# A change to a kernel

A Trainium2 kernel in Tile. Each change is traced through the code before it is run; then its result is given, and at the end why.

## The inputs

From the reference program:

~~~python
D_MODEL = 1024
BATCH = 1
SEQ = 512
DEPTH = 1
CHUNK = 64
D_MIX = D_MODEL
D_MLSTM = D_MIX // 2
N_MLSTM_HEADS = 4
DH_MLSTM = D_MLSTM // N_MLSTM_HEADS
CONV_W = 4
D_GMLP = D_MIX - D_MLSTM
N_GMLP_GROUPS = 8
DG_GMLP = D_GMLP // N_GMLP_GROUPS
GMLP_BLOCK = 128
D_IN = 4 * D_MLSTM + 2 * N_MLSTM_HEADS + 2 * D_GMLP
N_EXPERT_GROUPS = 4
EXPERTS_PER_GROUP = 8
N_EXPERTS = N_EXPERT_GROUPS * EXPERTS_PER_GROUP
TOP_K = 2
D_FF_EXPERT = 512
MOE_BLOCK = 128
EPS = 1e-6
DEPTH_2 = 2
N_MIXERS = 2
N_HGRN_LAYERS = (DEPTH_2 + 1) // 2
N_ATTN_LAYERS = DEPTH_2 // 2
HGRN_EXPAND = 128
HGRN_HEADS = D_MODEL // HGRN_EXPAND
HGRN_KEY_DIM = HGRN_EXPAND
HGRN_VAL_DIM = D_MODEL // HGRN_HEADS
HGRN_QK_WIDTH = HGRN_HEADS * HGRN_KEY_DIM
HGRN_V_WIDTH = HGRN_HEADS * HGRN_VAL_DIM
HGRN_IN_WIDTH = 2 * HGRN_QK_WIDTH + 2 * HGRN_V_WIDTH
HGRN_CHUNK = 64
ATTN_HEAD_DIM = 128
DILATED_GROUPS = ((128, 1), (512, 4), (2048, 16))
HEADS_PER_GROUP = 4
N_GROUPS = len(DILATED_GROUPS)
def setup_inputs(seed=0):
    out = dict(first_inputs(seed))
    for name, value in second_inputs(seed + 1).items():
        if name != "x":
            out[name + "_2"] = value
    return out
def setup_inputs(seed=0):
    import zlib
    import numpy as np
    out = dict(_drawn_inputs(seed))
    spreads = {}
    factors = {'b_igate': 64.0,
     'g_gmlp_v': 128.384,
     'b_spatial': 200.0,
     'b_router_group': 3.001,
     'b_router_expert': 3.042,
     'norm_mix_2': 3.174,
     'norm_ffn_2': 3.084,
     'hgrn_lb_logits_2': 2.816,
     'hgrn_out_norm_2': 4.092,
     'final_norm_2': 7.119}
    for name, (base, spread) in spreads.items():
        noise = np.random.default_rng([zlib.crc32(name.encode()), seed]).standard_normal(out[name].shape)
        drawn = base * np.exp(spread * noise) if base else spread * noise
        out[name] = __import__('jax').numpy.asarray(drawn.astype(out[name].dtype))
    for name, factor in factors.items():
        out[name] = (out[name] * factor).astype(out[name].dtype)
    return out
~~~

## The kernel

This version passes the check below. Parts that the changes do not touch are left out, as marked.

~~~python
from contextlib import ExitStack
import math
import numpy as np
import concourse.bass as bass
import concourse.tile as tile
from concourse import mybir
import concourse._compat as _compat
def _warn_once_fixed(msg, *args, **kwargs):
    pass
_compat.warn_once_per_call_stack = _warn_once_fixed
_compat.log.warn_once_per_call_stack = _warn_once_fixed
FT = mybir.dt.float32
FR = mybir.dt.float32r
BF = mybir.dt.bfloat16
I32 = mybir.dt.int32
AF = mybir.ActivationFunctionType
OP = mybir.AluOpType
AX = mybir.AxisListType
# ... lines 19 to 21 left out
MAGIC = float(0x5F3759DF)
def unit_list(ws):
    return [(w, u) for w in ws for u in range(2)]
class Kern:
    def __init__(s, tc, a):
        s.tc, s.nc, s.a = tc, tc.nc, a
        s.slot = 0
    def rsqrt(s, ss, scale, n, out=None):
        v, sm = s.nc.vector, s.small
        m = sm.tile([128, n], FT, name=f"rs_m{n}")
        v.tensor_scalar(m, ss, scale, EPS, op0=OP.mult, op1=OP.add)
        if out is None:
            y = sm.tile([128, n], FT, name=f"rs_y{n}")
        else:
            y = out
        v.tensor_scalar(y.bitcast(I32), m.bitcast(I32), -0.5, MAGIC, op0=OP.mult, op1=OP.add)
        v.tensor_scalar(m, m, -0.5, None, op0=OP.mult)
        t = sm.tile([128, n], FT, name=f"rs_t{n}")
        for _ in range(3):
            if n == 1:
                v.scalar_tensor_tensor(t, y, m, y, op0=OP.mult, op1=OP.mult)
            else:
                v.tensor_mul(t, y, y)
                v.tensor_mul(t, t, m)
            v.scalar_tensor_tensor(y, t, 1.5, y, op0=OP.add, op1=OP.mult)
        return y
    def evac_split(s, H, L, src, g=None):
        if g is None:
            s.nc.scalar.copy(H, src)
            s.nc.vector.tensor_sub(L, src, H.bitcast(FT))
        else:
            s.nc.scalar.activation(H, src, AF.Copy, scale=g)
            s.nc.vector.scalar_tensor_tensor(L, src, g, H.bitcast(FT), op0=OP.mult, op1=OP.subtract)
    def wload(s, src):
        tag = s.slots[s.slot % len(s.slots)]
        s.slot += 1
        if tag is None:
            w = []
            for i, nm in enumerate(("wH", "wL")):
                t = s.whl.tile([128, 1024], FR, name=nm)
                t = t.bitcast(FT)
                s.nc.sync.dma_start(t, src[:, i * 1024:(i + 1) * 1024])
# ... lines 64 to 67 left out
        s.nc.sync.dma_start(w, src)
        return w
    def wgain(s, src):
        pool, tag = s.slots[s.slot % len(s.slots)]
        s.slot += 1
        w = pool.tile([128, 2048], FT, name="raw", tag=tag, bufs=1)
        return s.row_bcast(w[:, 0:1024], src, 1024)
# ... lines 75 to 78 left out
    def wsplit(s, w, u, g=None):
        with s.tc.high_priority(offset=s.ahead):
            H = s.whl.tile([128, 1024], FR, name="wH")
            L = s.whl.tile([128, 1024], FR, name="wL")
            if g is None:
# ... lines 84 to 86 left out
                    s.evac_split(H[:, k * 512:(k + 1) * 512], L[:, k * 512:(k + 1) * 512],
                                 w[:, u * 1024 + k * 512:u * 1024 + (k + 1) * 512], g[:, k:k + 1])
        return H, L
    def split_x(s):
        H = s.xp.tile([128, 8, 512], FR, name="xH")
        L = s.xp.tile([128, 8, 512], FR, name="xL")
        return H, L
    def transpose_rows(s, h, i, x, halves=(0, 4)):
        nc = s.nc
        for k in halves:
            ps = s.ps.tile([128, 4, 128], FT, name="aux")
            for kk in range(4):
# ... lines 99 to 110 stand in the diff
            s.nc.tensor.transpose(ps[:, i], rc[:, i:i + 1].to_broadcast([128, 128]), s.ident)
        rb = pool.tile([128, 512], FT, name="rb")
        s.nc.scalar.copy(rb, ps.rearrange("p a b -> p (a b)"))
        return rb
    def norm_x(s, h):
        x = s.split_x()
        rc = s.small.tile([128, 4], FT, name="rc", bufs=2)
        with s.tc.high_priority(offset=400):
            for i in range(4):
                s.transpose_rows(h, i, x)
        for i in range(4):
            s.row_scales(h, rc, i)
        return x, rc
    def col(s, pool, src, n, name):
        t = pool.tile([128, n], FT, name=name)
        s.nc.scalar.dma_start(t, src)
        return t
    def dense(s, units, act, token_major, ks=None, blocks=False, g=None, order=None, pre=None):
        nc = s.nc
        out = []
        for _ in range(4):
            o = s.pm.tile([128, 512], FT, name="mm")
# ... lines 133 to 136 left out
        def split(ui):
            if ui not in W:
                w, u = units[ui]
                W[ui] = s.wsplit(w, u, None if g is None else g[:, 2 * ui:2 * ui + 2])
            return W[ui]
        seen = [0] * 4
        for k, j in order or [(k, j) for k in range(n) for j in range(4)]:
            H, L = split(k // 2)
            ka = k if ks is None else ks[k]
            c = (k % 2) * 512
            if token_major:
                js = j if blocks else slice(j * 128, (j + 1) * 128)
# ... lines 149 to 154 left out
            for p, (l, r) in enumerate(ops):
# ... lines 156 to 158 left out
    def add_h(s, h, i, n, o, rc=None):
        hs = h[:, i, n * 512:(n + 1) * 512]
        with s.tc.high_priority(offset=s.evac):
            if rc is None:
                s.nc.vector.tensor_add(hs, o, hs)
            else:
                s.nc.vector.scalar_tensor_tensor(hs, o, rc[:, i:i + 1], hs, op0=OP.mult, op1=OP.add)
    def out_rows(s, h, w, act, k0=0, rc=None):
# ... lines 167 to 169 left out
        for i in range(4):
            js = slice(i * 128, (i + 1) * 128)
            for n in range(2):
                o = s.pm.tile([128, 512], FT, name="mm")
                H, L = W[n]
                for k in range(2):
                    ws = slice(k * 512, (k + 1) * 512)
                    for p, (l, r) in enumerate(((aH, H), (aH, L), (aL, H))):
                        nc.tensor.matmul(o, l[:, k0 + k, js], r[:, ws], start=(k == 0 and p == 0), stop=(k == 1 and p == 2))
                s.add_h(h, i, n, o, rc)
    def out_half(s, h, n, w, act, ks, rc=None, tiles=False):
        order = [(k, i) for i in range(4) for k in range(4)] if tiles else None
# ... lines 182 to 193 stand in the diff
    def bcast(s, pool, src, n, tag="big", bufs=3):
        t = pool.tile([128, n], FT, name="bc", tag=tag, bufs=bufs)
        return s.row_bcast(t, src, n)
def mixer(s, h, later):
    nc, a, tc = s.nc, s.a, s.tc
    v = nc.vector
    cst = s.mx
    x = s.split_x()
    Wv = []
    for i in range(4):
        nc.sync.dma_start(h[:, i], a["x"][i * 128:(i + 1) * 128])
# ... lines 205 to 207 left out
    rc = s.small.tile([128, 4], FT, name="rc", bufs=2)
    for i in range(4):
        s.transpose_rows(h, i, x)
    for i in range(4):
        s.row_scales(h, rc, i)
# ... lines 213 to 225 left out
    sel = cst.tile([36, 4, 128], FR, name="sel")
    nc.gpsimd.dma_start(sel, a["sel36"])
    nc.gpsimd.affine_select(wsp, wsp, pattern=[[0, 8], [1, 128]], compare_op=OP.is_ge, fill=0.0, base=0,
# ... lines 229 to 232 left out
    o = s.dense(unit_list(Wv), x, True, g=g1, order=first)
    for i in range(4):
        nc.scalar.activation(va[:, i, :, 0:128], o[i].rearrange("p (h d) -> p h d", h=4), AF.Copy, scale=rc[:, i:i + 1])
    rb = s.spread(rc, cst)
# ... lines 237 to 239 left out
    for c in range(2):
        o = s.dense(unit_list([s.wload(a["w_in"][2 * c + 2 + i]) for i in range(2)]), x, False, g=g1)
        for j in range(4):
# ... lines 243 to 246 left out
            v.tensor_scalar(acc, xq[:, 3:515], cv[:, f, 3:4], None, op0=OP.mult)
            for i in range(3):
                v.scalar_tensor_tensor(acc, xq[:, i:i + 512], cv[:, f, i:i + 1], acc, op0=OP.mult, op1=OP.add)
            nc.scalar.activation(qk[:, f], acc, AF.Silu)
    later()
    wH = s.whl.tile([128, 8, 128], FR, name="wH")
    wL = s.whl.tile([128, 8, 128], FR, name="wL")
    for k in range(8):
        s.evac_split(wH[:, k], wL[:, k], wif[:, k], g1[:, k:k + 1])
    gp = s.pm.tile([128, 512], FT, name="mm")
    for k in range(8):
        for p, (l, r) in enumerate(((wH, x[0]), (wH, x[1]), (wL, x[0]))):
# ... lines 259 to 261 left out
    for b, dst in ((0, ir), (1, lf)):
        v.tensor_mul(dst, gp[32 * b:32 * b + 4], rb[32 * b:32 * b + 4])
        v.tensor_scalar(dst, dst, bif[0:4, b:b + 1], None, op0=OP.add)
    ab = s.wk.tile([4, 512], FT, name="row")
    v.tensor_scalar(ab, lf, 0.0, None, op0=OP.min)
    t = s.wk.tile([4, 512], FT, name="row")
    v.scalar_tensor_tensor(t, ab, 2.0, lf, op0=OP.mult, op1=OP.subtract)
# ... lines 269 to 272 left out
    v.tensor_tensor_scan(M, lf, ir, 0.0, op0=OP.add, op1=OP.max)
    ones = s.wk.tile([4, 512], FT, name="row")
# ... lines 275 to 277 left out
    for J in range(4):
        n = 512 - 128 * J
        r = s.wk.tile([4, 512], FT, name="rowA", tag="row")[:, :n]
        v.tensor_tensor_scan(r, ones[:, :n], lf[:, 128 * J:], 0.0, op0=OP.mult, op1=OP.add)
# ... lines 282 to 284 left out
        rs = cst.tile([36, n], FR, name=f"rowA{J}")
# ... lines 286 to 293 left out
    so = cst.tile([128, 4, 512], FT, name="so")
    o = s.dense(unit_list([s.wload(a["w_in"][6 + i]) for i in range(2)]), x, True, g=g1)
    for i in range(4):
        nc.scalar.activation(so[:, i], o[i], AF.Sigmoid, scale=rc[:, i:i + 1])
    z = so.rearrange("p i (h d) -> p i h d", h=4)
    nq = cst.tile([128, 4, 4], FT, name="nq")
    for hd in range(4):
        PT = []
        for J in range(4):
# ... lines 303 to 307 left out
            E = s.wk.tile([128, 512], FT, name="t2")
            nc.scalar.activation(E[:, :n], R[:, :n], AF.Exp, bias=colB[:, J, hd:hd + 1])
            nc.gpsimd.affine_select(E[:, 0:128], E[:, 0:128], pattern=[[1, 128]], compare_op=OP.is_ge, fill=0.0,
                                    base=0, channel_multiplier=-1)
            pt = s.wk.tile([128, n], FT, name=f"pt{J}")
            v.scalar_tensor_tensor(pt, S[:, :n], 128.0 ** -0.5, E[:, :n], op0=OP.mult, op1=OP.mult)
# ... lines 314 to 325 left out
    for i in range(4):
        nc.scalar.activation(vg[:, i], o[i], AF.Gelu_apprx_tanh, scale=rc[:, i:i + 1])
        sq = s.wk.tile([128, 512], FT, name="t2")
        nc.scalar.activation(sq, vg[:, i], AF.Square, accum_out=vss[:, i:i + 1])
    vr = s.rsqrt(vss, 1.0 / 512, 4)
    for i in range(4):
        v.scalar_tensor_tensor(vg[:, i], vg[:, i], vr[:, i:i + 1], gv, op0=OP.mult, op1=OP.mult)
    u = cst.tile([128, 4, 512], FT, name="u")
    o = s.dense(unit_list([s.wload(a["w_in"][10 + i]) for i in range(2)]), x, True, g=g1)
    for i in range(4):
        nc.scalar.activation(u[:, i], o[i], AF.Gelu_apprx_tanh, scale=rc[:, i:i + 1])
    aq = cst.tile([128, 4, 4], FT, name="aq")
    v.tensor_scalar(aq, nq, -1.0, None, op0=OP.mult)
# ... lines 339 to 342 left out
    zz = so
    for i in range(4):
        sq = s.wk.tile([128, 512], FT, name="t2")
        nc.scalar.activation(sq, zz[:, i], AF.Square)
        v.tensor_reduce(zss[:, i], sq.rearrange("p (g c) -> p g c", g=4), axis=AX.X, op=OP.add)
    v.tensor_mul(zss, zss, aq)
    v.tensor_mul(zss, zss, aq)
    zr = s.rsqrt(zss.rearrange("p a b -> p (a b)"), 1.0 / 128, 16)
    v.tensor_mul(zr, zr, aq.rearrange("p a b -> p (a b)"))
    for i in range(4):
        v.tensor_mul(z[:, i], z[:, i], zr[:, 4 * i:4 * i + 4, None].to_broadcast([128, 4, 128]))
    for g in range(8):
        gs = slice(g * 64, (g + 1) * 64)
        mx = s.ps.tile([128, 4, 64], FT, name="aux")
        nc.tensor.matmul(mx, wsp[:, g], vg[:, :, gs], start=True, stop=True)
        v.scalar_tensor_tensor(u[:, :, gs], mx, bs[:, g:g + 1], u[:, :, gs], op0=OP.add, op1=OP.mult)
    gss = cst.tile([128, 4, 8], FT, name="gss")
    for i in range(4):
        sq = s.wk.tile([128, 512], FT, name="t2")
        nc.scalar.activation(sq, u[:, i], AF.Square)
        v.tensor_reduce(gss[:, i], sq.rearrange("p (g c) -> p g c", g=8), axis=AX.X, op=OP.add)
    gr = s.rsqrt(gss.rearrange("p a b -> p (a b)"), 1.0 / 64, 32)
    for i in range(4):
        v.tensor_mul(u[:, i].rearrange("p (g c) -> p g c", g=8), u[:, i].rearrange("p (g c) -> p g c", g=8),
                     gr[:, 8 * i:8 * i + 8, None].to_broadcast([128, 8, 64]))
    def y_T(src, k0):
        for e in range(4):
            ps = s.ps.tile([128, 512], FT, name="aux")
            for i in range(4):
                nc.tensor.transpose(ps[:, i * 128:(i + 1) * 128], src[:, i, e * 128:(e + 1) * 128], s.ident)
# ... lines 373 to 381 left out
def pack_mixer(I):
# ... lines 383 to 386 left out
    order = [slice(1024, 1536), slice(0, 512), slice(512, 1024), slice(1536, 2048), slice(2568, 3080), slice(2056, 2568)]
    d = {}
    d["w_in"] = np.concatenate([half(o) for o in order])
# ... lines 390 to 395 left out
    d["g_y"] = c(np.concatenate([I["g_mlstm_out"][0], I["g_gmlp_out"][0]]).reshape(8, 128).T)
    d["g_gmlp_v"] = I["g_gmlp_v"][0]
    d["norm1_g"] = c(I["norm1_g"][0].reshape(8, 128).T)
    d["b_sp"] = c(I["b_spatial"][0].T)
# ... lines 400 to 407 left out
NE, CAP, NB = 32, 64, 16
def moe_tables(s):
# ... lines 410 to 413 left out
    brt = rt.tile([128, 36], FT, name="brt")
    nc.scalar.dma_start(brt, bass.AP(tensor=a["b_rt"].tensor, offset=a["b_rt"].offset, ap=[[0, 128], [1, 36]]))
    tab = rt.tile([128, 3, 128], FT, name="tab")
    nc.scalar.dma_start(tab, a["moe_tab"])
    io = rt.tile([128, 512], FT, name="io")
    nc.scalar.dma_start(io, a["iota512"])
    order = rt.tile([128, 2, 128], BF, name="order")
    nc.gpsimd.memset(order[:, 1], 1.0)
    nc.gpsimd.tensor_copy(order[:, 0], tab[:, 2])
    for k in range(8):
        v.tensor_scalar(wr[:, k], wr[:, k], g2[:, k:k + 1], None, op0=OP.mult)
    return g2, wr, brt, tab, io, order
# ... lines 426 to 432 stand in the diff
    def T(name, *shape, p=128, dt=FT):
# ... lines 434 to 444 stand in the diff
                nc.tensor.transpose(ps[:, kk, :], h[:, i, (k + kk) * 128:(k + kk + 1) * 128], s.ident)
            if k == 0:
                nc.scalar.copy(xt[:, k:k + 4], ps)
            else:
                v.tensor_copy(xt[:, k:k + 4], ps)
        lt = s.ps.tile([36, 128], FT, name="aux")
        for k in range(8):
            nc.tensor.matmul(lt, wr[:, k], xt[:, k], start=(k == 0), stop=(k == 7))
        lc = wk.tile([36, 128], FT, name="lc", tag="sg", bufs=2)
        nc.scalar.copy(lc, lt)
        nc.tensor.transpose(pl[i][:, i], lc, s.ident[0:36, 0:36])
        s.row_scales(h, rc, i)
# ... lines 457 to 478 stand in the diff
        v.tensor_tensor(l.rearrange("p i (g e) -> p i g e", g=4),
                        lg[:, ts, 4:36].rearrange("p i (g e) -> p i g e", g=4),
                        pen[:, ts, :, None].to_broadcast([128, n, 4, 8]), op=OP.add)
        first_max(l, 32, row[:, 64:96], m1, E1, f1)
# ... lines 483 to 502 stand in the diff
        for j in range(i + 1):
            nc.tensor.matmul(pr[:, i], strict if j == i else ones, A[:, j], start=(j == 0), stop=(j == i))
# ... lines 505 to 525 stand in the diff
    pg = T("pg", 4)
    v.tensor_reduce(pg, eg, axis=AX.X, op=OP.add)
    v.reciprocal(pg, pg)
    wt = T("wt", 2, 4, 4)
    d = T("d", 4)
    v.tensor_sub(d, m2, m1)
    nc.scalar.activation(d, d, AF.Exp)
    q = T("q", 4)
    v.tensor_scalar(q, d, 1.0, None, op0=OP.add)
    v.reciprocal(q, q)
    v.tensor_mul(q, q, pg)
    v.memset(wt, 0.0)
# ... lines 538 to 540 left out
    v.tensor_copy(wt[:, 0, :, 2], rc)
    wp = T("wp", 2, 4, 2, 4, dt=FR)
    v.tensor_copy(wp[:, :, :, 0], wt)
    v.tensor_sub(wp[:, :, :, 1], wt, wp[:, :, :, 0].bitcast(FT))
    def overflow_slots():
        cn = rank[:, 4]
        nb = T("nb", 32)
        v.tensor_scalar(nb, cn, float(CAP), None, op0=OP.is_gt)
        for j in range(2, 512 // CAP):
            v.scalar_tensor_tensor(nb, cn, float(CAP * j), nb, op0=OP.is_gt, op1=OP.add)
        oe = T("oe", 32)
        v.tensor_tensor_scan(oe, io[:, 1:2].to_broadcast([128, 32]), nb, 0.0, op0=OP.mult, op1=OP.add)
        ob = T("ob", 32)
        v.tensor_sub(ob, oe, nb)
        c2 = T("c2", 32)
        v.tensor_sub(c2, ob, row[:, 32:64])
        v.tensor_scalar(c2, c2, float(CAP), float((NE - 1) * CAP), op0=OP.mult, op1=OP.add)
# ... lines 558 to 568 stand in the diff
        v.tensor_mul(b1, b1, b2)
        v.tensor_tensor(b1, b1, row[0:1, None, 32:64].to_broadcast([1, NB, 32]), op=OP.mult)
        ef = T("ef", NB, p=1)
        v.tensor_reduce(ef, b1, axis=AX.X, op=OP.add)
        ei = T("ei", NB + 1, p=1, dt=I32)
        v.tensor_copy(ei[:, 0:NB], ef)
        v.tensor_scalar(ei[:, NB:NB + 1], oe[0:1, 31:32], -1.0, 0.0, op0=OP.add, op1=OP.max)
        return rel, ei
    def gather(rel, nsl):
        o1 = wk.tile([128, 4, 256], FR, name="oh1", bufs=1)
        os = wk.tile([128, 4, 256], FR, name="ohs", bufs=1)
        for i in range(4):
            v.tensor_scalar(o1[:, i, :nsl], io[:, :nsl], rel[:, 0, i:i + 1], None, op0=OP.is_equal)
# ... lines 582 to 588 stand in the diff
            ps = s.ps.tile([128, 2, 256], FT, name="aux")
            for kk in range(2):
                n = 0
                ks = slice((k + kk) * 128, (k + kk + 1) * 128)
                for i in range(4):
                    for x in (xnH, xnL):
                        nc.tensor.matmul(ps[:, kk, :nsl], x[:, i, ks], os[:, i, :nsl], start=(n == 0), stop=(n == 7))
                        n += 1
                nc.scalar.activation(xg[:, k + kk, :nsl], ps[:, kk, :nsl], AF.Copy, scale=g2[:, k + kk:k + kk + 1])
        np_ = (nsl + 127) // 128
        m = min(nsl, 128)
        pa = s.ps.tile([128, 2, 2, 4], FT, name="aux")
        for p in range(np_):
            n = 0
            for r, o in enumerate((os, o1)):
                for i in range(4):
                    nc.tensor.matmul(pa[:m, p], o[:, i, p * 128:p * 128 + m], wp[:, r, i],
                                     start=(n == 0), stop=(n == 7))
                    n += 1
        ax = wk.tile([128, 2, 4], FT, name="ax", bufs=3)
        v.tensor_copy(ax[:m, :np_], pa[:m, :np_, 0])
        v.tensor_add(ax[:m, :np_], pa[:m, :np_, 1], ax[:m, :np_])
        return xg, ax
    def hidden(pg_, pu, ax, m):
        sg = wk.tile([128, 512], FT, name="sg", bufs=2)
        nc.scalar.activation(sg[:m], pg_, AF.Silu, scale=ax[:m, 2:3])
        v.scalar_tensor_tensor(sg[:m], pu, ax[:m, 2:3], sg[:m], op0=OP.mult, op1=OP.mult)
# ... lines 616 to 629 stand in the diff
            for k, r in enumerate((yH, yL)):
                nc.tensor.matmul(pc, ot[:m, i * 128:(i + 1) * 128], r[:m], start=(k == 0), stop=(k == 1))
            s.add_h(h, i, n, pc)
    def mlp(xg, c0, ax, W):
        pg_ = s.pm.tile([128, 512], FT, name="gu", bufs=2)
        pu = s.pm.tile([128, 512], FT, name="gu", bufs=2)
        for ps, w in ((pg_, 0), (pu, 1)):
            for k in range(8):
                for b, ww in enumerate(W):
                    nc.tensor.matmul(ps[64 * b:64 * b + 64], xg[:, k, c0 + 64 * b:c0 + 64 * b + 64],
                                     s.part(ww[w][k // 4], k % 4), start=(k == 0), stop=(k == 7))
        hT, ot = hidden(pg_, pu, ax, 128)
        y = []
        for n in range(2):
            pd = s.pm.tile([128, 512], FT, name="dn", bufs=4)
            for f in range(4):
                for b, ww in enumerate(W):
                    nc.tensor.matmul(pd[64 * b:64 * b + 64], hT[:, f, 64 * b:64 * b + 64], s.part(ww[2][n], f),
                                     start=(f == 0), stop=(f == 3))
            y.append(pd)
        for n in range(2):
            scatter(n, y[n], ax, ot, 128)
# ... lines 652 to 655 left out
    def mlp1(xg, ax, W):
        pg_ = s.pm.tile([128, 512], FT, name="gu", bufs=2)
        pu = s.pm.tile([128, 512], FT, name="gu", bufs=2)
        for ps, w in ((pg_, 0), (pu, 1)):
            for k in range(4):
                for b in range(2):
                    nc.tensor.matmul(ps[64 * b:64 * b + 64], xg[:, k + 4 * b, :CAP], s.part(W[w][b], k),
                                     start=(k == 0), stop=(k == 3))
        t = wk.tile([64, 2, 512], FT, name="fold", tag="oh1", bufs=1)
        hT, ot = hidden(fold(t[:, 0], pg_), fold(t[:, 1], pu), ax, CAP)
        for n in range(2):
            pd = s.pm.tile([128, 512], FT, name="dn", bufs=4)
            for f in range(2):
                for b in range(2):
                    nc.tensor.matmul(pd[64 * b:64 * b + 64], hT[:, f + 2 * b, :CAP], s.part(W[2][n], f + 2 * b),
                                     start=(f == 0), stop=(f == 1))
            scatter(n, fold(t[:, n], pd), ax, ot, CAP)
    def load_pair(p):
        W = [([None] * 2, [None] * 2, [None] * 2) for _ in range(2)]
        for w, nm in enumerate(("w_gate", "w_up", "w_down")):
            for hf in range(2):
                for b in range(2):
                    W[b][w][hf] = s.wload(a[nm][2 * p + b, hf])
        return W
    def rel_of(base):
        r = wk.tile([128, 2, 4], FT, name="rel", bufs=2)
        v.tensor_scalar(r, slot, -float(base), None, op0=OP.add)
        return r
    def load_one(e):
        W = ([None] * 2, [None] * 2, [None] * 2)
        for w, nm in enumerate(("w_gate", "w_up", "w_down")):
            for hf in range(2):
# ... lines 688 to 694 stand in the diff
        if g == 0:
            rel, ei = overflow_slots()
        if g == 4:
            xo, ao = gather(rel, CAP)
        if g < 7:
            cur = gather(rel_of(256 * (g + 1)), 256)
        mlp(xg, 128, ax[:, 1], load_pair(2 * g + 1))
        if g == 5:
            e0 = nc.values_load(ei[0:1, 0:1], engines=(ET.SP,), min_val=0, max_val=NE - 1,
                                skip_runtime_bounds_check_because=why)
            mlp1(xo, ao[:, 0], load_one(e0))
    early()
    s.slots = s.spare
    nrem = nc.values_load(ei[0:1, NB:NB + 1], min_val=0, max_val=NB - 1, skip_runtime_bounds_check_because=why)
    with tc.For_i(0, nrem, 1) as it:
        e = nc.values_load(ei[0:1, bass.ds(it + 1, 1)], engines=(ET.SP,), min_val=0, max_val=NE - 1,
                           skip_runtime_bounds_check_because=why)
        v.tensor_scalar(rel, rel, -float(CAP), None, op0=OP.add)
        W = load_one(e)
        xo, ao = gather(rel, CAP)
        mlp1(xo, ao[:, 0], W)
def pack_moe(I):
# ... lines 717 to 723 left out
    d["norm2_g"] = c(I["norm2_g"][0].reshape(8, 128).T)
# ... lines 725 to 735 left out
def ffn(s, h, gain, w_in, w_dn):
    nc, v = s.nc, s.nc.vector
    x, rc = s.norm_x(h)
    rb = s.spread(rc, s.hp)
    def up_chunk(c):
        H = s.hp.tile([128, 4, 512], FR, name="hidH", bufs=2)
        L = s.hp.tile([128, 4, 512], FR, name="hidL", bufs=2)
# ... lines 743 to 756 left out
    def down_chunk(c, hid):
        if c < 5:
            for n in range(2):
                s.out_half(h, n, s.wload(w_dn[2 * c + n]), hid, range(4), rc)
        else:
            s.out_rows(h, s.wload(w_dn[10]), hid, 0, rc)
    prev = None
    for c in range(6):
        cur = up_chunk(c)
        if prev is not None:
            down_chunk(c - 1, prev)
        prev = cur
    down_chunk(5, prev)
def between(s, h, gbc):
    x = s.split_x()
    with s.tc.high_priority(offset=400):
# ... lines 773 to 775 left out
    r1 = s.small.tile([128, 4], FT, name="rc", bufs=2)
    r2 = s.small.tile([128, 4], FT, name="rc", bufs=2)
    for i in range(4):
        s.row_scales(h, r1, i)
    for i in range(4):
        s.nc.vector.scalar_tensor_tensor(h[:, i], h[:, i], r1[:, i:i + 1], gbc, op0=OP.mult, op1=OP.mult)
        s.row_scales(h, r2, i)
    s.nc.vector.tensor_mul(r2, r2, r1)
    return x, r2
def hgrn(s, h, gain, x, rc):
    nc, v, a = s.nc, s.nc.vector, s.a
    cst, wk, hp = s.hc, s.wk, s.hp
    rb = s.spread(rc, cst)
# ... lines 789 to 793 left out
    v.tensor_sub(lt, lt, lm[:, None, :].to_broadcast([128, 3, 8]))
# ... lines 795 to 813 left out
    def features(u):
# ... lines 815 to 819 left out
        for j in range(2):
            col = slice(2 * u + j, 2 * u + j + 1)
            b = hp.tile([128, 512], FT, name="b", bufs=4)
            with s.tc.high_priority(offset=s.evac):
# ... lines 824 to 827 left out
            v.tensor_scalar(kt, kt, oml[:, col], 1e-37, op0=OP.mult, op1=OP.max)
            hd.append([None, kt, None, b])
        for j in range(2):
            q = hp.tile([128, 512], FT, name="qs", bufs=4)
            with s.tc.high_priority(offset=s.evac):
# ... lines 833 to 835 left out
        for j in range(2):
            col = slice(2 * u + j, 2 * u + j + 1)
# ... lines 838 to 840 left out
            v.tensor_tensor_scan(b, cm, t, 0.0, op0=OP.mult, op1=OP.add)
# ... lines 842 to 846 left out
    def values(u):
# ... lines 848 to 850 left out
        for i in range(4):
            nc.scalar.activation(vt[:, i], o[i][:, 0:256], AF.Copy, scale=rc[:, i:i + 1])
        for i in range(4):
            nc.scalar.activation(gs[:, i], o[i][:, 256:512], AF.Silu, scale=rc[:, i:i + 1])
        return vt, gs
    def scores(q, k, ck, b):
        A = hp.tile([128, 4, 64], FT, name="A", bufs=4)
        B = hp.tile([128, 4, 64], FT, name="B", bufs=4)
        def products(ps, kk, qq):
            for c in range(4):
                for p in range(2):
                    cs = slice(c * 128 + 64 * p, c * 128 + 64 * p + 64)
                    nc.tensor.matmul(ps[64 * p:64 * p + 64, c], kk[:, cs], qq[:, cs], start=True, stop=True)
        ps = s.ps.tile([128, 4, 64], FT, name="aux")
        products(ps, k, q)
        v.tensor_mul(A, ps, dg[:, None, :].to_broadcast([128, 4, 64]))
        for lv, w in enumerate((1, 2, 4, 8, 16, 32, 64)):
# ... lines 868 to 871 left out
            r = V(b)[:, :, 0, w - 1:w].to_broadcast([128, n, w])
# ... lines 873 to 877 left out
            if w < 64:
                products(ps, D, D)
                v.copy_predicated(A, lvm[:, lv, None, :].to_broadcast([128, 4, 64]), ps)
# ... lines 881 to 887 left out
        eT = s.small.tile([128, 2], FT, name="eT")
        nc.scalar.activation(eT, b3[:, 1:3, 127], AF.Exp)
        K = wk.tile([128, 6, 128], FT, name="K", bufs=1)
        v.tensor_tensor(K[:, 0:3], b3[:, 0:3, 127:128].to_broadcast([128, 3, 128]),
                        ck[:, 0:384].rearrange("p (c t) -> p c t", c=3), op=OP.add)
# ... lines 893 to 908 left out
    def read(j, ABC, vt, gs, yT):
        A, B, C = ABC
        hs = slice(j * 128, (j + 1) * 128)
        po = s.ps.tile([128, 4, 128], FT, name="aux")
        for I in range(4):
            cross = blocks.get(I, ())
            for n, (J, p) in enumerate(cross):
# ... lines 916 to 921 left out
        sq = s.junk.tile([128, 4, 128], BF, name="sq", tag="junk")
        ss = s.small.tile([128, 4], FT, name="ss4")
        for i in range(4):
            nc.scalar.activation(sq[:, i], po[:, i], AF.Square, accum_out=ss[:, i:i + 1])
        r = s.rsqrt(ss, 1.0 / 128, 4)
        v.tensor_mul(y, y, r[:, :, None].to_broadcast([128, 4, 128]))
# ... lines 928 to 934 left out
    for u in range(4):
# ... lines 936 to 940 left out
        yT = hp.tile([128, 2, 512], FR, name="hyH", bufs=2), hp.tile([128, 2, 512], FR, name="hyL", bufs=2)
# ... lines 942 to 946 left out
def attn(s, h, gain, x, rc):
    nc, v, a = s.nc, s.nc.vector, s.a
    cst, wk, hp = s.hc, s.wk, s.hp
    sc = 128.0 ** -0.5
    rb = s.spread(rc, cst)
    cs = cst.tile([128, 2, 512], FT, name="cs")
    nc.scalar.dma_start(cs, a["rope"])
    am = cst.tile([128, 4, 128], FT, name="am")
    nc.scalar.dma_start(am, a["attn_mask"])
    sel = cst.tile([36, 4, 128], FR, name="sel")
    nc.gpsimd.dma_start(sel, a["sel36"])
    for i in range(2):
        v.tensor_mul(cs[:, i], cs[:, i], rb)
# ... lines 960 to 964 left out
    def rope(ps, dst):
# ... lines 966 to 968 left out
        v.tensor_mul(dst, ps, cs[:, 0])
        v.tensor_mul(t, t, cs[:, 1])
        v.tensor_add(dst, dst, t)
# ... lines 972 to 974 left out
    for g in range(3):
        qk = []
        for kind in range(2):
            i0 = (kind * 3 + g) * 2
            o = s.dense(unit_list([s.wload(a["attn_w"][i0 + i]) for i in range(2)]), x, False, g=gain)
            for j in range(4):
                t = hp.tile([128, 512], FT, name="qk", tag="s2", bufs=s.s2)
                with s.tc.high_priority(offset=100):
                    rope(o[j], t)
                qk.append(t)
        for j in range(4):
# ... lines 986 to 988 left out
            if g == 0:
                for n0 in (0, 2):
# ... lines 991 to 998 left out
                    else:
                        v.tensor_tensor(S[:, 2:4], ps, am[:, None, 0:2].to_broadcast([128, 2, 2, 128]), op=OP.add)
            else:
# ... lines 1002 to 1006 left out
                m = am[:, 1 if g == 1 else 2, None, :].to_broadcast([128, 4, 128])
                v.tensor_tensor(S[:, :, 0], ps, m, op=OP.add)
            if g == 0:
                v.tensor_reduce(mx[:, g, 0:1, j], S[:, 0:1, 1], axis=AX.X, op=OP.max)
                v.tensor_reduce(mx[:, g, 1:4, j], S[:, 1:4].rearrange("p n a b -> p n (a b)"), axis=AX.X, op=OP.max)
            else:
                v.tensor_reduce(mx[:, g, :, j], S[:, :, 0], axis=AX.X, op=OP.max)
            nm = s.small.tile([128, 4], FT, name="nm")
            v.tensor_scalar(nm, mx[:, g, :, j], -sc, None, op0=OP.mult)
            for n in range(4):
                a0 = nk - 1 if n == 0 else 0
                nc.scalar.activation(S[:, n, a0:], S[:, n, a0:], AF.Exp, bias=nm[:, n:n + 1], scale=sc,
                                     accum_out=ls[:, g, n, j:j + 1])
# ... lines 1020 to 1028 left out
    for st, src in (("m", mx), ("l", ls)):
        for g in range(3):
            ps = s.ps.tile([128, 512], FT, name="aux")
            for n in range(4):
                nc.tensor.transpose(ps[0:4, n * 128:(n + 1) * 128], src[:, g, n], s.ident)
            t = hp.tile([4, 512], FT, name="row", tag="s2", bufs=s.s2)
# ... lines 1035 to 1049 left out
    for g in range(3):
        v.tensor_mul(rows["m", g], rows["m", g], M)
        t = hp.tile([36, 512], FR, name="row", tag="s2", bufs=s.s2)
# ... lines 1053 to 1056 left out
    for g in range(3):
        i0 = (6 + g) * 2
        xx = x if g == 0 else tuple(t.rearrange("p k (u r) -> p k r u", r=4) for t in x)
        o = s.dense(unit_list([s.wload(a["attn_w"][i0 + i]) for i in range(2)]), xx, True, blocks=(g > 0), g=gain)
        vt = []
        for i in range(4):
            t = hp.tile([128, 512], FT, name="vt", tag="s2", bufs=s.s2)
            nc.scalar.activation(t, o[i], AF.Copy, scale=(rc if g == 0 else rp)[:, i:i + 1])
            vt.append(t)
        V.append(vt)
    for g in range(3):
# ... lines 1068 to 1070 left out
        elif g == 2:
            oT = hp.tile([128, 4, 512], FR, name="oH"), hp.tile([128, 4, 512], FR, name="oL")
        g0 = 4 if g == 1 else 0
        for j in range(4):
            pb = s.ps.tile([128, 512], FT, name="aux")
            nc.tensor.matmul(pb, sel[:, j], rows["w", g], start=True, stop=True)
            bc = wk.tile([128, 512], FT, name="t2", bufs=s.t2)
            nc.scalar.copy(bc, pb)
            po = s.ps.tile([128, 4, 128], FT, name="aux")
            js = slice(j * 128, (j + 1) * 128)
# ... lines 1081 to 1095 left out
def pack_blk2(I):
# ... lines 1097 to 1131 left out
    for i, w in enumerate((1, 2, 4, 8, 16, 32)):
# ... lines 1133 to 1150 left out
def build(tc, a, out):
    s, nc = Kern(tc, a), tc.nc
    s.ahead = 300
    s.logits_first = 400
    s.evac = 100
    with ExitStack() as top:
        def pool(c, name, bufs=1, **kw):
            return c.enter_context(tc.tile_pool(name=name, bufs=bufs, reuse_waits="tile", **kw))
        cst = pool(top, "cst")
        s.small = pool(top, "small", 3)
        s.junk = pool(top, "junk")
# ... lines 1162 to 1170 left out
            nc.vector.tensor_mul(gn[:, 0], gn[:, 0], gn[:, 4])
            return moe_tables(s)
        with ExitStack() as c1:
            s.rt = pool(c1, "rt")
            with ExitStack() as c:
                s.slots = own
                s.xp, s.wk, s.mx = pool(c, "xp1"), pool(c, "wk1", 2), pool(c, "mx")
                s.pm, s.ps = pool(c, "pm1", 5, space=PSUM), pool(c, "ps1", 3, space=PSUM)
                rt = []
                mixer(s, h, lambda: rt.append(tables()))
            with ExitStack() as c:
                more = pool(c, "raw2", side="right")
# ... lines 1183 to 1189 stand in the diff
                    s.slot = 0
                    s.first = [s.wload(a["hgrn_w"][i]) for i in range(2)]
                    s.gbc = s.wgain(a["final_g"])
                    s.ahead = 0
                    s.pre = {i: s.wsplit(*unit_list(s.first)[i], gn[:, 0, 2 * i:2 * i + 2]) for i in range(3)}
                    s.ahead = 300
                moe(s, h, rt[0], early)
        s.slots = own
        s.slot = 0
        with ExitStack() as c:
            s.xp = pool(c, "xp3")
            s.pm, s.ps = pool(c, "pm3", 5, space=PSUM), pool(c, "ps3", 3, space=PSUM)
            s.t2, s.s2 = 5, 28
            for l, mixing in enumerate((hgrn, attn)):
                with ExitStack() as cc:
                    s.hp, s.hc, s.wk = pool(cc, f"hp{l}"), pool(cc, f"hc{l}"), pool(cc, f"wk{l}", 2)
                    x, rc = between(s, h, s.gbc) if l == 0 else s.norm_x(h)
                    mixing(s, h, gn[:, 2 * l], x, rc)
                with ExitStack() as cc:
                    s.hp = pool(cc, f"hf{l}")
                    if l == 1:
                        gs = pool(cc, "fn")
                        gbc = s.bcast(gs, a["final_norm"], 1024, bufs=1)
                    ffn(s, h, gn[:, 2 * l + 1], a[f"ffn_w{l}"], a[f"ffn_d{l}"])
                    if l == 1:
# ... lines 1215 to 1222 stand in the diff
    d.update(pack_mixer(I))
    d.update(pack_moe(I))
    d.update(pack_blk2(I))
    return d
def kernel(**inputs):
    import concourse.bacc as bacc
    from concourse.bass_utils import run_bass_kernel_spmd
    nc = bacc.Bacc("TRN2", target_bir_lowering=False, num_devices=1)
    arrays, args = {}, {}
    for name, x in pack(inputs).items():
        x = np.ascontiguousarray(x)
# ... lines 1234 to 1240 left out
~~~

## The check

Each version is built for the chip and then run in the instruction-level simulator with its race detector on. The run must end, and the outputs must be finite and agree with the reference within bounds. A version can fail by a data race, a semaphore race, a deadlock, NaN or inf, wrong values, a read of memory that it has not written, or a refusal by the build. The simulator fills memory that was never written with NaN and refuses most reads of bytes that still belong to an earlier tile. Tile gives a tile its slot at its first write; tiles of one tag take their slots in the order in which the code first writes them, while other ready work may be reordered; a deadlock over slots is found when the kernel is built.

## Change 1, to the kernel above

~~~diff
--- before.py
+++ after.py
@@ -99,12 +99,13 @@
                 nc.tensor.transpose(ps[:, kk, :], h[:, i, (k + kk) * 128:(k + kk + 1) * 128], s.ident)
             sl = (slice(None), slice(k, k + 4), slice(i * 128, (i + 1) * 128))
             s.evac_split(x[0][sl], x[1][sl], ps)
-    def row_scales(s, h, rc, i):
+    def row_scales(s, h, rc, i, c=None):
         nc = s.nc
+        c = i if c is None else c
         sq = s.junk.tile([128, 1024], BF, name="junk")
         ss = s.small.tile([128, 1], FT, name="ss")
         nc.scalar.activation(sq, h[:, i], AF.Square, accum_out=ss)
-        s.rsqrt(ss, 1.0 / 1024, 1, out=rc[:, i:i + 1])
+        s.rsqrt(ss, 1.0 / 1024, 1, out=rc[:, c:c + 1])
     def spread(s, rc, pool):
         ps = s.ps.tile([128, 4, 128], FT, name="aux")
         for i in range(4):
@@ -182,12 +183,6 @@
         o = s.dense(unit_list([w]), act, True, ks=ks, order=order)
         for i in range(4):
             s.add_h(h, i, n, o[i], rc)
-    def row_norm(s, dst, src, gbc):
-        sq = s.junk.tile([128, 1024], BF, name="junk")
-        ss = s.small.tile([128, 1], FT, name="ss")
-        s.nc.scalar.activation(sq, src, AF.Square, accum_out=ss)
-        r = s.rsqrt(ss, 1.0 / 1024, 1)
-        s.nc.vector.scalar_tensor_tensor(dst, src, r, gbc, op0=OP.mult, op1=OP.mult)
     def row_bcast(s, t, src, n):
         s.nc.scalar.dma_start(t, bass.AP(tensor=src.tensor, offset=src.offset, ap=[[0, 128], [1, n]]))
         return t
@@ -426,7 +421,7 @@
 def moe(s, h, tables, early):
     nc, a, tc = s.nc, s.a, s.tc
     v = nc.vector
-    mo, wk = s.mo, s.wk
+    mo, wk, late = s.mo, s.wk, s.late
     g2, wr, brt, tab, io, order = tables
     row, ids = tab[:, 0], tab[:, 1, 0:4]
     strict, ones = order[:, 0], order[:, 1]
@@ -434,11 +429,13 @@
         t = mo.tile([p, *shape], dt, name=name)
         return t
     rc = s.small.tile([128, 4], FT, name="rc", bufs=2)
-    pa = s.pm.tile([128, 4, 36], FT, name="dn", bufs=4)
-    pb = s.pm.tile([128, 4, 36], FT, name="dn", bufs=4)
-    pl = [pa, pa, pa, pb]
+    pl = []
+    for b0, b1 in ((0, 2), (2, 4), (4, 4)):
+        if b1 > b0:
+            t = s.pm.tile([128, 4, 36], FT, name="dn", bufs=4)
+            pl += [t] * (b1 - b0)
     def logits(i):
-        xt = wk.tile([128, 8, 128], FT, name="xt", tag="xg", bufs=2)
+        xt = wk.tile([128, 8, 128], FT, name="xt", tag=("oh1", "ohs")[i % 2], bufs=1)
         for k in (0, 4):
             ps = s.ps.tile([128, 4, 128], FT, name="aux")
             for kk in range(4):
@@ -457,22 +454,27 @@
     lg, pen, l1 = T("lg", 4, 36), T("pen", 4, 4), T("l1", 4, 32)
     A = T("A", 4, 32, dt=BF)
     gm, og, gf = T("gm", 4), T("ge", 4, 4), T("gf", 4)
-    m1, E1, f1 = T("m1", 4), T("E1", 4, 32), T("f1", 4)
-    m2, E2, f2 = T("m2", 4), T("E2", 4, 32), T("f2", 4)
+    E = T("E", 2, 4, 32)
+    m1, E1, f1 = T("m1", 4), E[:, 0], T("f1", 4)
+    m2, E2, f2 = T("m2", 4), E[:, 1], T("f2", 4)
     gl = lg[:, :, 0:4]
     def choose(i0, n):
         ts = slice(i0, i0 + n)
         def wide(x, k):
             return x[:, ts, None].to_broadcast([128, n, k])
+        def mix(dst, x, c, k, t, op0, op1):
+            if n == 1:
+                v.scalar_tensor_tensor(dst[:, 0], x[:, 0], c[:, ts], t, op0=op0, op1=op1)
+            else:
+                v.tensor_tensor(dst, x, wide(c, k), op=op0)
+                v.tensor_tensor(dst, dst, t[:, None, :].to_broadcast([128, n, k]), op=op1)
         def first_max(x, k, order, m, e, f):
             e = e[:, ts]
             v.tensor_reduce(m[:, ts], x, axis=AX.X, op=OP.max)
-            v.tensor_tensor(e, x, wide(m, k), op=OP.is_equal)
-            v.tensor_tensor(e, e, order[:, None, :].to_broadcast([128, n, k]), op=OP.mult)
+            mix(e, x, m, k, order, OP.is_equal, OP.mult)
             v.tensor_reduce(f[:, ts], e, axis=AX.X, op=OP.max)
             v.tensor_tensor(e, e, wide(f, k), op=OP.is_equal)
-        v.tensor_tensor(lg[:, ts], pl[i0][:, ts], wide(rc, 36), op=OP.mult)
-        v.tensor_tensor(lg[:, ts], lg[:, ts], brt[:, None, :].to_broadcast([128, n, 36]), op=OP.add)
+        mix(lg[:, ts], pl[i0][:, ts], rc, 36, brt, OP.mult, OP.add)
         first_max(gl[:, ts], 4, row[:, 96:100], gm, og, gf)
         v.tensor_scalar(pen[:, ts], og[:, ts], -1.0, 1e30, op0=OP.add, op1=OP.mult)
         l = l1[:, ts]
@@ -483,20 +485,27 @@
         v.scalar_tensor_tensor(l, E1[:, ts], -2e30, l, op0=OP.mult, op1=OP.add)
         first_max(l, 32, row[:, 64:96], m2, E2, f2)
         v.tensor_add(A[:, ts], E1[:, ts], E2[:, ts])
-    with tc.high_priority(offset=s.logits_first):
-        for i in range(4):
-            logits(i)
-    choose(0, 3)
-    choose(3, 1)
     xnH = mo.tile([128, 4, 1024], FR, name="xnH")
     xnL = mo.tile([128, 4, 1024], FR, name="xnL")
-    for i in range(4):
+    def halves(i):
         nc.scalar.copy(xnH[:, i], h[:, i])
         nc.gpsimd.tensor_sub(xnL[:, i], h[:, i], xnH[:, i].bitcast(FT))
     def warm(n):
         pw = s.pm.tile([128, 512], FT, name="gu", bufs=2)
         for i in range(n):
-            nc.tensor.matmul(pw, xnH[:, 3, 0:128], xnH[:, 3, 0:512], start=True, stop=True)
+            nc.tensor.matmul(pw, xnH[:, 2, 0:128], xnH[:, 2, 0:512], start=True, stop=True)
+    with tc.high_priority(offset=s.logits_first):
+        for i in range(4):
+            logits(i)
+            if i < 3:
+                halves(i)
+            if i == 2 - 1:
+                choose(0, 2)
+            if i == 4 - 1:
+                choose(2, 4 - 2)
+    if 4 < 4:
+        choose(4, 4 - 4)
+    halves(3)
     warm(24)
     pr = s.ps.tile([128, 5, 32], FT, name="aux")
     for i in range(4):
@@ -505,21 +514,20 @@
     for j in range(4):
         nc.tensor.matmul(pr[:, 4], ones, A[:, j], start=(j == 0), stop=(j == 3))
     warm(12)
+    def pick(name, x):
+        q = wk.tile([128, 2, 4, 32], FT, name="pq", bufs=1)
+        v.tensor_mul(q, E, x)
+        t = T(name, 2, 4)
+        v.tensor_reduce(t, q, axis=AX.X, op=OP.add)
+        return t
+    base = pick("base", row[:, None, None, 0:32].to_broadcast([128, 2, 4, 32]))
+    slot = pick("slot", pr[:, None, 0:4].to_broadcast([128, 2, 4, 32]))
+    over = T("over", 2, 4)
+    v.tensor_scalar(over, slot, float(CAP), float(2 * NE * CAP), op0=OP.is_ge, op1=OP.mult)
+    v.tensor_add(over, over, base)
+    v.tensor_add(slot, slot, over)
     rank = T("rank", 5, 32)
     v.tensor_copy(rank, pr)
-    over = T("over", 4, 32)
-    v.tensor_scalar(over, rank[:, 0:4], float(CAP), float(2 * NE * CAP), op0=OP.is_ge, op1=OP.mult)
-    sl = T("sl", 4, 32)
-    v.tensor_tensor(sl, rank[:, 0:4], row[:, None, 0:32].to_broadcast([128, 4, 32]), op=OP.add)
-    v.tensor_add(over, over, sl)
-    def pick(name, x):
-        t = T(name, 2, 4)
-        for r, e in enumerate((E1, E2)):
-            q = T(name + "q", 4, 32)
-            v.tensor_mul(q, e, x)
-            v.tensor_reduce(t[:, r], q, axis=AX.X, op=OP.add)
-        return t
-    slot = pick("slot", over)
     eg = T("eg", 4, 4)
     v.tensor_sub(eg, gl, gm[:, :, None].to_broadcast([128, 4, 4]))
     nc.scalar.activation(eg, eg, AF.Exp)
@@ -558,11 +566,12 @@
         so = T("so", 4, 32)
         v.scalar_tensor_tensor(so, rank[:, 0:4], float(CAP), c2[:, None, :].to_broadcast([128, 4, 32]),
                                op0=OP.is_ge, op1=OP.mult)
-        v.tensor_add(so, so, sl)
-        rel = pick("relo", so)
+        v.tensor_add(so, so, rank[:, 0:4])
+        rel = pick("relo", so[:, None].to_broadcast([128, 2, 4, 32]))
+        v.tensor_add(rel, rel, base)
         v.tensor_scalar(rel, rel, -float(NE * CAP), None, op0=OP.add)
-        b1 = wk.tile([1, NB, 32], FT, name="b1", tag="ot", bufs=2)
-        b2 = wk.tile([1, NB, 32], FT, name="b2", tag="ot", bufs=2)
+        b1 = late.tile([1, NB, 32], FT, name="b1", tag="ot", bufs=2)
+        b2 = late.tile([1, NB, 32], FT, name="b2", tag="ot", bufs=2)
         bb = row[0:1, 100:100 + NB, None].to_broadcast([1, NB, 32])
         v.tensor_tensor(b1, ob[0:1, None, :].to_broadcast([1, NB, 32]), bb, op=OP.is_le)
         v.tensor_tensor(b2, oe[0:1, None, :].to_broadcast([1, NB, 32]), bb, op=OP.is_gt)
@@ -582,7 +591,7 @@
             v.scalar_tensor_tensor(os[:, i, :nsl], io[:, :nsl], rel[:, 1, i:i + 1], o1[:, i, :nsl].bitcast(FT),
                                    op0=OP.is_equal, op1=OP.add)
         if nsl == 256:
-            xg = wk.tile([128, 8, 256], FT, name="xg", bufs=2)
+            xg = late.tile([128, 8, 256], FT, name="xg", bufs=2)
         else:
             xg = wk.tile([128, 8, nsl], FT, name="xo", bufs=1)
         for k in range(0, 8, 2):
@@ -616,14 +625,14 @@
         pt = s.ps.tile([128, 4, 128], FT, name="aux")
         for f in range(4):
             nc.tensor.transpose(pt[:, f, :m], sg[:m, f * 128:(f + 1) * 128], s.ident[:m, :m])
-        hT = wk.tile([128, 4, 128], FT, name="hT", bufs=2)
+        hT = late.tile([128, 4, 128], FT, name="hT", bufs=2)
         nc.scalar.copy(hT[:, :, :m], pt[:, :, :m])
-        ot = wk.tile([128, 512], FR, name="ot", bufs=2)
+        ot = late.tile([128, 512], FR, name="ot", bufs=2)
         v.tensor_scalar(ot[:m], io[:m], ax[:m, 1:2], None, op0=OP.is_equal)
         return hT, ot
     def scatter(n, y, ax, ot, m):
-        yH = wk.tile([128, 512], FR, name="yH", tag="yH", bufs=2)
-        yL = wk.tile([128, 512], FR, name="yL", tag="yL", bufs=2)
+        yH = late.tile([128, 512], FR, name="yH", tag="yH", bufs=2)
+        yL = late.tile([128, 512], FR, name="yL", tag="yL", bufs=2)
         s.evac_split(yH[:m], yL[:m], y, ax[:m, 0:1])
         for i in range(4):
             pc = s.pm.tile([128, 512], FT, name="dn", bufs=4)
@@ -688,7 +697,7 @@
                 W[w][hf] = s.wload(a[nm][bass.ds(e, 1), hf].rearrange("a p n -> p (a n)"))
         return W
     why = "sums of one-hots over the experts"
-    cur = gather(rel_of(0), 256)
+    cur = gather(slot, 256)
     for g in range(8):
         xg, ax = cur
         mlp(xg, 0, ax[:, 0], load_pair(2 * g))
@@ -1183,7 +1192,7 @@
                 s.spare = [(more, f"m{i}") for i in range(6)]
                 s.slots = own + s.spare + [None] * 3
                 s.slot = 0
-                s.mo, s.wk = pool(c, "mo"), pool(c, "wk2", 2)
+                s.late, s.mo, s.wk = pool(c, "late", 2), pool(c, "mo"), pool(c, "wk2", 2)
                 s.pm, s.ps = pool(c, "pm2", space=PSUM), pool(c, "ps2", 2, space=PSUM)
                 def early():
                     s.slots = own
@@ -1215,8 +1224,13 @@
                         with tc.high_priority(offset=400):
                             for i in range(4):
                                 o = gs.tile([128, 1024], FT, name="o", bufs=4)
-                                s.row_norm(o, h[:, i], gbc)
-                                nc.sync.dma_start(out[i * 128:(i + 1) * 128], o)
+                                r = s.small.tile([128, 1], FT, name="r1")
+                                s.row_scales(h, r, i, 0)
+                                for n in range(2 if i == 3 else 1):
+                                    cs = slice(n * 512, (n + 1) * 512) if i == 3 else slice(0, 1024)
+                                    nc.vector.scalar_tensor_tensor(o[:, cs], h[:, i, cs], r, gbc[:, cs], op0=OP.mult,
+                                                                   op1=OP.mult)
+                                    nc.sync.dma_start(out[i * 128:(i + 1) * 128, cs], o[:, cs])
 def pack(inputs):
     I = {k: np.asarray(v) for k, v in inputs.items()}
     d = {"x": np.ascontiguousarray(I["x"][0]), "ident": np.eye(128, dtype=np.float32)}
~~~

### Trace

1. The diff, hunk by hunk.
- `row_scales` gains an output column `c`, default `i`.
- `row_norm` is removed.
- `moe` reads `s.late`.
- `pl` becomes two `dn` PSUM tiles, `[t0, t0, t1, t1]`; `xt` moves from tag `xg` (2 slots) to tags `oh1`/`ohs` (1 slot each).
- `E1`, `E2` become views of `E` [128,2,4,32]; helper `mix` is added.
- `halves(i)` and `choose(0, 2)`, `choose(2, 2)` are interleaved with `logits`; `warm` reads `xnH[:, 2]`.
- `pick` works on all of `E` through a new tile `pq`; `over` becomes [128,2,4], the shape of `slot` and of the new `base`; `slot` reads `pr` in PSUM; `sl` is removed.
- `overflow_slots` uses `rank` and `base`; `b1`, `b2` move to `late`.
- `xg`, `hT`, `ot`, `yH`, `yL` move to `late`.
- The first gather takes `slot` instead of `rel_of(0)`.
- Pool `late` is opened before `mo` and `wk2`.
- The final norm is inlined; row block 3 is written and stored in two halves.

2. `row_scales`. The mixer, `norm_x`, `between` and `logits` pass three arguments, so `c = i` and the column is unchanged. `row_norm` has no caller left in the printed lines; its one printed use is replaced in the last hunk.

3. `pl`. The loop gives (0,2): one tile twice; (2,4): a second tile twice; (4,4): skipped. Two of four `dn` slots are used. `nc.tensor.transpose(pl[i][:, i], ...)` writes t0 columns 0, 1 and t1 columns 2, 3. `choose(0, 2)` reads `pl[0][:, 0:2]` after `logits(1)`; `choose(2, 2)` reads `pl[2][:, 2:4]` after `logits(3)`. Does a second transpose into the bank harm the first result? The Trainium skill, page "PSUM — Partial Sum Buffer", states that a first matmul clears the written-bits, not the data, and nothing accumulates here. The DVE read of t0 can overlap the PE write of t1; they are two live tiles in different banks. `rc[:, ts]` is written by `s.row_scales(h, rc, i)` at the end of each `logits(i)`, before each `choose`.

4. Slots of `oh1` and `ohs`. Trip 0 takes `oh1`, trip 1 `ohs`, trip 2 `oh1`, trip 3 `ohs`. `xt` is 8×128×4 = 4096 bytes; `o1` and `os` are 4×256×4 = 4096 bytes; `fold` is 2×512×4 = 4096. The tag size is unchanged and `bufs=1` agrees with the other tiles. Can trip 2 wait for ever? Its first write needs `xt` of trip 0 released; the last reader is `matmul(lt, wr[:, k], xt[:, k])`, which needs only `wr` and an `aux` slot. `aux` has 2 slots: `ps`(k=0), `ps`(k=4), then `lt` takes the first once its copy into `xt` ends. The wait points backward in program order, as does the wait of the first `o1` on trip 2 and of `os` on trip 3. Both copies fill `xt[:, 0:4]` and `xt[:, 4:8]`, so no stale byte is read.

5. `mix`. Both calls have n = 2, so the `n == 1` branch is never traced, and `if 4 < 4` is false. The `else` branch is the two old instructions: `tensor_tensor(dst, x, wide(c, k), op=op0)` then the broadcast of `t`. For `lg` one tensor input is in PSUM (`pl`), `wide(rc, 36)` is SBUF, which is legal for DVE. In `first_max`, `e = e[:, ts]` of `E[:, 0]` is [128,2,32]. The two calls cover i = 0,1 and 2,3 for both halves of `E`, so `E` and `A` are full before `pick` and `pr`.

6. `halves` and `warm`. `halves(0..2)` run in the loop, `halves(3)` after it; all four blocks of `xnH`, `xnL` are written before the gather matmuls. The GpSimd subtraction has only SBUF operands. `warm(24)` reads `xnH[:, 2, 0:512]`, written at trip 2, and its output `pw` is unread.

7. Values of `slot`. Before: one-hot pick of `rank + row + 4096·[rank ≥ 64]`, with 2·32·64 = 4096. After: `slot` = picked rank, `over = [slot ≥ 64]·4096`, `over += base`, `slot += over`. `over` is formed before `slot` is updated. For rank 10, base 192: 202 both ways. For rank 70: 70+192+4096 = 4358 both ways. The equality needs `E` one-hot per row; `first_max` ends in `is_equal` against the maximum of mask×order, unchanged from before. All values are integers below 2^24, exact in fp32.

8. Operands of `pick`. `tensor_mul(q, E, x)`: for `base`, `x` is SBUF with steps 0, 0, 1; for `slot`, `pr[:, None, 0:4]` is the single PSUM input, free counts 2, 4, 32 with step 0 on the first. Three free dims also appear in the printed `l.rearrange("p i (g e) -> p i g e")` line, and the page "SBUF — State Buffer" gives operands a 4-D layout. `pr[:, 0:4]` is written by the loop with `start=(j == 0), stop=(j == i)`, `pr[:, 4]` next, both before the read in program order; same-bank PE and DVE accesses within a tile are serialized by Tile. `tensor_copy(rank, pr)` still follows, so the `aux` slot is released after it. `pq` has one slot: each `q` is read by its `tensor_reduce` before the next is written, 1024 bytes in all.

9. `overflow_slots`. Before: `so = [rank ≥ 64]·c2 + rank + row`, picked, minus 2048. After: `so = [rank ≥ 64]·c2 + rank`, picked, plus `base`, minus 2048. The sum is the same, and `sl` has no remaining use in printed lines. `base` lives in `mo` under its own name and is never overwritten. `b1`, `b2` take both `ot` slots in `late` at g = 0, after the first `mlp` has written one `ot`. That `ot` is released by the scatter matmuls, earlier in program order; `b1` is 16×32×4 = 2048 bytes, equal to `ot`.

10. `gather(slot, 256)`. `rel_of(0)` was `slot + (-0.0)`. `gather` only reads `rel[:, 0, i:i + 1]` and `rel[:, 1, i:i + 1]`; `slot` is [128,2,4] and stays intact for `rel_of(256 * (g + 1))`.

11. Space. The tags `xg`, `hT`, `ot`, `yH`, `yL` move between pools open over the same scope: 16384 + 4×4096 bytes leave `wk2` and enter `late`. In `mo`, `sl`, `slotq`, `reloq` (512 each) go, `over` shrinks from 512 to 32, `base` adds 32; `pq` adds 1024 in `wk2`. The net is about 1 KiB less. Whether lines 652 to 655 or 689 to 694 allocate under a moved tag is partly left out; the printed `load_one` and `fold` uses name none. The new pool order shifts addresses over the freed mixer pools; tiles there are written before they are read, by steps 4 to 9.

12. Final norm. `r` [128,1], tag `r1`, 3 slots in `small`; `s.row_scales(h, r, i, 0)` writes `r[:, 0:1]` as the `out` of `rsqrt`. Trips 0 to 2 write `o[:, 0:1024]` and store it whole. Trip 3 writes `o[:, 0:512]`, stores `out[384:512, 0:512]`, then the same for 512:1024. The DRAM ranges are disjoint, rows of 2048 bytes, and each store reads only columns just written. `r1 = s.small.tile(..., name="rc")` in `between` carries the tag `rc`, so no tag clashes.

13. Weighing. No step reached a failure: the arithmetic is equal, the slot waits point backward, space shrinks. The riskiest new access is the broadcast PSUM read `pick("slot", pr[:, None, 0:4]...)`, closed by the `pr` matmul loops that precede it and by its single PSUM input; next is `xt` on single-slot tags, closed by the `lt` matmuls. A build refusal over the pool layout remains the residual risk. The forecast is that the version passes.

Verdict before the run: it passes the check (chance of passing: 84 in 100).

### Result

The version passed the check.

## Why change 1 passed

A near version read memory that it had not written, or went out of bounds:

~~~text
RuntimeError: Attempt to read data for psum tensor dn_1896 (id: 108) accessed memory that's potentially conflicting with
  - mm_1811 (line 133, 
~~~

From that version to this one:

~~~diff
--- before.py
+++ after.py
@@ -430,7 +430,9 @@
         return t
     rc = s.small.tile([128, 4], FT, name="rc", bufs=2)
-    pa = s.pm.tile([128, 4, 36], FT, name="dn", bufs=4)
-    pb = s.pm.tile([128, 4, 36], FT, name="dn", bufs=4)
-    pl = [pa, pa, pa, pb]
+    pl = []
+    for b0, b1 in ((0, 2), (2, 4), (4, 4)):
+        if b1 > b0:
+            t = s.pm.tile([128, 4, 36], FT, name="dn", bufs=4)
+            pl += [t] * (b1 - b0)
     def logits(i):
         xt = wk.tile([128, 8, 128], FT, name="xt", tag=("oh1", "ohs")[i % 2], bufs=1)
~~~

The place most at risk is the pairing of `pl` with the new `choose` calls. `choose(i0, n)` reads `pl[i0][:, ts]`, one tile for the whole range, while `logits(i)` writes `pl[i][:, i]`. The rule comes from the code: all blocks of one `choose` call must have been written into the tile `pl[i0]`.

The loop over `((0, 2), (2, 4), (4, 4))` keeps this, through `pl += [t] * (b1 - b0)`. Blocks 0, 1 share the first tile and blocks 2, 3 the second, the ranges of `choose(0, 2)` and `choose(2, 4 - 2)`.

The near version kept `pl = [pa, pa, pa, pb]`. There `choose(2, 4 - 2)` reads `pa[:, 2:4]`, but block 3 went to `pb`, so `pa[:, 3]` is never written. The message names a read of `dn_1896`, likely `pa`, against `mm_1811`, the `mm` tile that `dense` allocates (line 132, line 133 after the line added to `row_scales`), which held those PSUM bytes earlier. In the kernel before the change the same list was safe: `choose(0, 3)` and `choose(3, 1)` split where `pa` and `pb` split.

On a chip (not run) the read would take old PSUM contents as the logits of block 3: the Trainium skill, page "PSUM — Partial Sum Buffer", states that a first matmul clears bits and leaves unwritten bytes with their old data.

The trace in hindsight. The forecast was right. Step 3 decided it: it matched the indices each transpose writes with those each `choose` reads. Step 13 ranked other accesses as riskier; the near run failed at `pl`.

Step 11 is right in "The net is about 1 KiB less": three tiles of 512 go and `over` loses 480, 2016 bytes; `base` (32) and `pq` (1024) add 1056; the drop is 960 bytes, close, so only the side claim "shifts addresses" remains a guess. Step 11 also rested on the left-out lines 652 to 655; it is wrong to group lines 689 to 694 with them, since those are printed in the diff and contain no `tile` call. The build for the chip settles the open doubt about a refusal over the pool layout; the broadcast PSUM read is settled in the simulator only.

To carry over. When a change regroups the reads of a result spread over several PSUM tiles, list for each read the tile and slice it takes, and check that every index of that slice was written into that same tile.
